# A change to a kernel

A Trainium2 kernel in Tile for eight cores. Each change is traced through the code before it is run; then its result is given, and at the end why.

## The inputs

From the reference program:

~~~python
D_MODEL = 1024
BATCH = 1
SEQ = 1024
DEPTH = 1
GLA_HEADS = 4
GLA_V = D_MODEL // 2
GLA_DV = GLA_V // GLA_HEADS
GLA_DK = GLA_DV // 2
GLA_QK = GLA_HEADS * GLA_DK
GLA_GATE_RANK = 16
GLA_GATE_NORMALIZER = 16.0
HGRN_HEADS = 4
HGRN_V = D_MODEL - GLA_V
HGRN_DV = HGRN_V // HGRN_HEADS
HGRN_DK = 128
HGRN_K = HGRN_HEADS * HGRN_DK
MIX_WIDTH = GLA_V + HGRN_V
CHUNK = 64
D_FF = 4 * D_MODEL
N_MOD = 6
EPS = 1e-6
IN_SPLITS = (GLA_QK, GLA_QK, GLA_V, GLA_GATE_RANK, GLA_V,
             HGRN_K, HGRN_K, HGRN_V, HGRN_V)
IN_WIDTH = sum(IN_SPLITS)
IN_OFFSETS = [int(o) for o in np.cumsum(IN_SPLITS)[:-1]]
kernel_name = "hymba_style_gla_hgrn2_adaln_layer"
_drawn_inputs = setup_float32
def setup_float32(seed: int = 0) -> dict:
    key = jax.random.key(0)
    ks = jax.random.split(key, 14)
    nrm = jax.random.normal
    f32 = jnp.float32
    return {
        "x": nrm(ks[0], (BATCH, SEQ, D_MODEL), f32),
        "c": nrm(ks[1], (BATCH, D_MODEL), f32),
        "w_ada": nrm(ks[2], (DEPTH, D_MODEL, N_MOD * D_MODEL), f32) * (D_MODEL ** -0.5),
        "b_ada": nrm(ks[3], (DEPTH, N_MOD * D_MODEL), f32) * 0.02,
        "w_in": nrm(ks[4], (DEPTH, D_MODEL, IN_WIDTH), f32) * (D_MODEL ** -0.5),
        "gla_gate_w2": nrm(ks[5], (DEPTH, GLA_GATE_RANK, GLA_QK), f32) * (GLA_GATE_RANK ** -0.5),
        "gla_gate_b2": nrm(ks[6], (DEPTH, GLA_QK), f32) * 0.02,
        "gla_norm_g": 1.0 + 0.02 * nrm(ks[7], (DEPTH, GLA_DV), f32),
        "hgrn_lb_logits": nrm(ks[8], (DEPTH + 1, HGRN_K), f32) * 0.1,
        "hgrn_norm_g": 1.0 + 0.02 * nrm(ks[9], (DEPTH, HGRN_DV), f32),
        "w_out": nrm(ks[10], (DEPTH, MIX_WIDTH, D_MODEL), f32) * (MIX_WIDTH ** -0.5),
        "w_mlp1": nrm(ks[11], (DEPTH, D_MODEL, D_FF), f32) * (D_MODEL ** -0.5),
        "w_mlp2": nrm(ks[12], (DEPTH, D_FF, D_MODEL), f32) * (D_FF ** -0.5),
        "final_norm_g": 1.0 + 0.02 * nrm(ks[13], (D_MODEL,), f32),
    }
def setup_float32(seed=0):
    import zlib
    import numpy as np
    out = dict(_drawn_inputs(seed))
    spreads = {}
    factors = {'gla_gate_b2': 8.0,
     'gla_norm_g': 8.0,
     'hgrn_lb_logits': 8.0,
     'hgrn_norm_g': 8.0,
     'final_norm_g': 2.838}
    for name, (base, spread) in spreads.items():
        noise = np.random.default_rng([zlib.crc32(name.encode()), seed]).standard_normal(out[name].shape)
        drawn = base * np.exp(spread * noise) if base else spread * noise
        out[name] = __import__('jax').numpy.asarray(drawn.astype(out[name].dtype))
    for name, factor in factors.items():
        out[name] = (out[name] * factor).astype(out[name].dtype)
    return out
def setup_inputs():
    return {k: jnp.asarray(v).astype(jnp.bfloat16) for k, v in setup_float32(0).items()}
~~~

## The kernel

This version passes the check below.

~~~python
import ml_dtypes
import numpy as np
import concourse.bass as bass
import concourse.tile as tile
from concourse import mybir
from concourse.expressions import smax, smin
from concourse.libnrt import get_dma_mask_from_physical, logical_to_physical_core_id
from concourse.replica_groups import PhysicalAddress
from contextlib import ExitStack
F32 = mybir.dt.float32
BF16 = mybir.dt.bfloat16
ACT = mybir.ActivationFunctionType
ALU = mybir.AluOpType
AX = mybir.AxisListType
ENG = mybir.EngineType
ALL = ("core_a", "core_b", "hbm")
GROUPS = [list(range(8))]
EPS = 1e-6
def input_shard_spec():
    return {
        "c": (None, ALL),
        "w_ada": (None, ALL, None),
    }
def _core_table():
    tab = np.zeros((8, 128, 8), np.float32)
    for r in range(8):
        h = float(r >= 4)
        g = 1.0 - h
        tab[r, :, 0] = h
        tab[r, :, 1] = g
        tab[r, :, 3] = -h
        tab[r, :, 4] = np.log(1.0 if h else 0.25)
        tab[r, :, 6] = 1.0 if h else 1.0 / 16.0
        tab[r, :, 7] = -tab[r, :, 6]
    return tab
def kernel(tc, ins, outs):
    nc = tc.nc
    out = outs[0]
    x, c, w_ada, b_ada = ins["x"], ins["c"], ins["w_ada"], ins["b_ada"]
    w_in, w2g, b2g = ins["w_in"], ins["gla_gate_w2"], ins["gla_gate_b2"]
    w_out, w_m1, w_m2 = ins["w_out"], ins["w_mlp1"], ins["w_mlp2"]
    core_tab = nc.inline_tensor(_core_table(), name="core_tab")
    mask_np = np.zeros((128, 64), np.float32)
    for s in range(128):
        mask_np[s, s % 64:] = 1.0
    cst_np = np.concatenate([np.eye(128, dtype=np.float32), mask_np], axis=1).astype(ml_dtypes.bfloat16)
    cst_d = nc.inline_tensor(cst_np, name="cst")
    pid = nc.partition_id(engines=[ENG.SP, ENG.Activation, ENG.Pool])
    mx = smax(pid - 4, 0)
    g = smin(smax(pid - 3, 0), 1)
    hd = pid - g * 4
    odd = pid % 2
    def at(v, hi):
        return nc.s_assert_within(v, 0, hi)
    with ExitStack() as st:
        per = st.enter_context(tc.tile_pool(name="per", bufs=1))
        psA = st.enter_context(tc.tile_pool(name="psA", bufs=1, space=bass.MemoryType.PSUM))
        early = per
        def bank(nm, tag, dt=F32):
            return psA.tile([128, 512 if dt == F32 else 1024], dt, name=nm, tag=tag)
        def ptile(sh, dt, nm, **kw):
            return per.tile(list(sh), dt, name=nm, **kw)
        mg0 = ptile([128, 8, 16], F32, "mg0")
        mg1 = ptile([128, 8, 32], F32, "mg1")
        mT = [ptile([128, 8, 64], BF16, f"mT{h}") for h in range(2)]
        h2x = [ptile([128, 2, 8, 64], BF16, f"h2x{h}") for h in range(2)]
        prx = [ptile([128, 8, 64], F32, f"prx{h}") for h in range(2)]
        xT = [[ptile([128, 8, 4, 64], BF16, f"xT{h}{b}") for b in range(2)] for h in range(2)]
        every = [ptile([128, 8, 512], BF16, f"every{h}") for h in range(2)]
        for e in every:
            nc.vector.memset(e[:], 0.0)
        ms = ExitStack()
        ms.enter_context(tc.manual_schedule(engines={ENG.PE, ENG.Activation, ENG.DVE, ENG.SP}))
        cx = ExitStack()
        cc = cx.enter_context(tc.collective(
            replica_groups=GROUPS, shared_outs=[mg0[:], mg1[:], mT[0][:], mT[1][:], *(t[:] for p in xT for t in p),
                                               *(t[:, 1] for t in h2x), *(t[:] for t in prx), *(e[:] for e in every)], sems=14))
        big = []
        def after(i, j, why):
            tc.add_manual_dep(
                i.ins, j.ins.name,
                mybir.DependencyInfo(mybir.DependencyClass.Sync, mybir.DependencyReason.DATA), reason=why)
        def load(dst, src, depth=3):
            i = nc.sync.dma_start(out=dst, in_=src)
            big.append(i)
            if len(big) > depth:
                after(i, big[-1 - depth], "limit the loads in flight")
            return i
        def wcols(off, n):
            return w_in[0, :, bass.ds(at(off, 3600 - n), n)].rearrange("(k p) f -> p k f", p=128)
        xo = ptile([128, 1024], BF16, "xo")
        nc.sync.dma_start(out=xo[0:64, :], in_=x[0, bass.ds(at(pid * 64, 448), 64), :])
        nc.scalar.dma_start(out=xo[64:128, :], in_=x[0, bass.ds(at(pid * 64 + 512, 960), 64), :])
        c_t = ptile([128, 1], BF16, "c_t")
        nc.sync.dma_start(out=c_t[:], in_=c[0, :].rearrange("(p o) -> p o", o=1))
        wa0 = ptile([128, 2048], BF16, "wa0", tag="wa0")
        cst = ptile([128, 192], BF16, "cst")
        nc.sync.dma_start(out=cst[:], in_=cst_d[:, :])
        ident, mask = cst[:, 0:128], cst[:, 128:192]
        wlr = ptile([128, 8, 16], BF16, "wlr")
        nc.sync.dma_start(out=wlr[:], in_=w_in[0, :, 1024:1040].rearrange("(k p) f -> p k f", p=128))
        nc.sync.dma_start(out=wa0[:], in_=w_ada[0, :, 0:2048])
        tab = ptile([128, 8], F32, "tab")
        nc.gpsimd.dma_start(out=tab[:], in_=core_tab[bass.ds(pid, 1), :, :].rearrange("o p f -> (o p) f"))
        w2t = ptile([16, 128], BF16, "w2t")
        b2t = ptile([1, 128], BF16, "b2t")
        nc.gpsimd.memset(w2t[:], 0.0)
        nc.gpsimd.memset(b2t[:], 0.0)
        nc.gpsimd.dma_start(out=w2t[:, 0:64], in_=w2g[0, :, bass.ds(at(hd * 64, 192), 64)])
        nc.gpsimd.dma_start(out=b2t[:, 0:64], in_=b2g[:, bass.ds(at(hd * 64, 192), 64)])
        bada_t = ptile([48, 128], BF16, "bada_t")
        nc.gpsimd.dma_start(out=bada_t[:], in_=b_ada[0, :].rearrange("(j p) -> j p", p=128))
        wz = ptile([128, 8, 128], BF16, "wz")
        wq = ptile([128, 8, 128], BF16, "wq")
        wv = ptile([128, 8, 128], BF16, "wv")
        wg = ptile([128, 8, 128], BF16, "wg")
        nc.sync.dma_start(out=wz[:], in_=wcols(pid * 128 + 1552, 128))
        nc.sync.dma_start(out=wq[:, :, 0:64], in_=wcols(pid * 64 + mx * 64 + g * 1296, 64))
        nc.sync.dma_start(out=wq[:, :, 64:128], in_=wcols(pid * 64 + mx * 64 + g * 1104 + 256, 64))
        lbl = ptile([128, 2], BF16, "lbl")
        ng = ptile([128, 2], BF16, "ng")
        for i in range(2):
            nc.sync.dma_start(
                out=lbl[:, i:i + 1],
                in_=ins["hgrn_lb_logits"][i, bass.ds(at(hd * 128, 384), 128)].rearrange("(p o) -> p o", o=1))
        nc.sync.dma_start(out=ng[:, 0:1], in_=ins["gla_norm_g"][0, :].rearrange("(p o) -> p o", o=1))
        nc.sync.dma_start(out=ng[:, 1:2], in_=ins["hgrn_norm_g"][0, :].rearrange("(p o) -> p o", o=1))
        flagH, flagG = tab[:, 0:1], tab[:, 1:2]
        ones = ptile([128, 128], BF16, "ones")
        nc.vector.memset(ones[:], 1.0)
        ones1 = ptile([1, 512], BF16, "ones1")
        nc.vector.memset(ones1[:], 1.0)
        epsc = ptile([128, 1], F32, "epsc")
        nc.vector.memset(epsc[:], EPS)
        scz = []
        for h in range(2):
            z = ptile([128, 4, 128], BF16, f"scz{h}")
            nc.vector.memset(z[:], 0.0)
            scz.append(z)
        warm = ptile([128, 512], BF16, "warm")
        nc.vector.memset(warm[:], 1.0)
        nc.scalar.preload_act_table_set("natural_log_exp_and_others")
        xs = ptile([128, 2], F32, "xs")
        sj = ptile([128, 1024], BF16, "sj")
        ct = ptile([128, 1], F32, "ct")
        nc.scalar.activation(sj[:, 0:512], xo[:, 0:512], ACT.Square, accum_out=xs[:, 0:1])
        nc.vector.scalar_tensor_tensor(sj[:, 512:], xo[:, 512:], 1.0, xo[:, 512:], ALU.mult, ALU.mult, accum_out=xs[:, 1:2])
        xr = ptile([128, 1], F32, "xr")
        nc.vector.tensor_tensor(xr[:], xs[:, 0:1], xs[:, 1:2], ALU.add)
        nc.scalar.activation(ct[:], c_t[:], ACT.Exp, scale=-1.0)
        nc.vector.tensor_scalar(ct[:], ct[:], 1.0, None, op0=ALU.add)
        nc.vector.reciprocal(ct[:], ct[:])
        cs = ptile([128, 1], BF16, "cs")
        nc.vector.tensor_tensor(cs[:], c_t[:], ct[:], ALU.mult)
        nc.scalar.activation(xr[:], xr[:], ACT.Ln, scale=1.0 / 1024, bias=epsc[:])
        nc.scalar.activation(xr[:], xr[:], ACT.Exp, scale=-0.5)
        xn = ptile([128, 1024], BF16, "xn")
        nc.vector.tensor_scalar(xn[:], xo[:], xr[:], None, op0=ALU.mult)
        pslr = bank("pslr", "p3", BF16)
        plv = pslr[:].rearrange("p (k c) -> p k c", k=8)
        for k in range(8):
            nc.tensor.transpose(plv[0:16, k, :], wlr[:, k, :], ident)
        lrT = ptile([16, 8, 128], BF16, "lrT")
        nc.scalar.copy(lrT[:], plv[0:16])
        pst = bank("pst", "p0", BF16)
        ptv = pst[:].rearrange("p (k c) -> p k c", k=8)
        for k in range(8):
            nc.tensor.transpose(ptv[:, k, :], xn[:, k * 128:(k + 1) * 128], ident)
        xnT = [ptile([128, 8, 64], BF16, f"xnT{h}") for h in range(2)]
        nc.vector.tensor_copy(xnT[0][:], ptv[:, :, 0:64])
        nc.vector.tensor_scalar(w2t[:], w2t[:], tab[0:16, 1:2], None, op0=ALU.mult)
        nc.vector.tensor_scalar(b2t[:], b2t[:], tab[0:1, 1:2], None, op0=ALU.mult)
        nc.scalar.copy(xnT[1][:], ptv[:, :, 64:128])
        psm = bank("psm", "p4")
        for j in range(16):
            nc.tensor.matmul(psm[:, j:j + 1], wa0[:, j * 128:(j + 1) * 128], cs[:], start=True, stop=True)
        mp0 = ptile([128, 16], F32, "mp0")
        nc.vector.tensor_copy(mp0[:], psm[:, 0:16])
        inc = cc.remote_dma_broadcast_einops(mg0[:], mp0[:], remote_sem=cc.sems[0], repeat="R p f -> S p R f")
        cc.wait_inc(cc.sems[0], inc, acquire=[mg0[:]])
        for h in range(2):
            for b in range(2):
                inc = cc.remote_dma_broadcast_einops(
                    xT[h][b][:].rearrange("p r k c -> p r (k c)"), xnT[h][:, b * 4:b * 4 + 4, :].rearrange("p k c -> p (k c)"),
                    remote_sem=cc.sems[4 + 2 * h + b], repeat="R p f -> S p R f")
                cc.wait_inc(cc.sems[4 + 2 * h + b], inc, acquire=[xT[h][b][:]])
        psb = bank("psb", "p5", BF16)
        nc.tensor.transpose(psb[:, 0:48], bada_t[:], ident[0:48, 0:48])
        bad = ptile([128, 48], F32, "bad")
        nc.vector.tensor_copy(bad[:], psb[:, 0:48])
        wze = ptile([128, 8, 128], BF16, "wze")
        for hh in range(2):
            psz = bank(f"psz{hh}", f"p{6 + hh}")
            pzv = psz[:].rearrange("p (k c) -> p k c", k=4)
            for k in range(4):
                nc.tensor.matmul(pzv[:, k, :], lrT[:, hh * 4 + k, :], w2t[:], start=True, stop=True)
            nc.vector.scalar_tensor_tensor(wze[:, hh * 4:hh * 4 + 4, :], wz[:, hh * 4:hh * 4 + 4, :], flagH, pzv, ALU.mult, ALU.add)
        xoT = ptile([128, 8, 128], BF16, "xoT")
        pso = bank("pso", "p1", BF16)
        pov = pso[:].rearrange("p (k c) -> p k c", k=8)
        for k in range(8):
            nc.tensor.transpose(pov[:, k, :], xo[:, k * 128:(k + 1) * 128], ident)
        nc.scalar.copy(xoT[:], pov)
        def warmup(n):
            wm = bank(f"wm{len(warmed)}", "p5")
            warmed.append(n)
            for i in range(n):
                nc.tensor.matmul(wm[:], ones[:], warm[:], start=True, stop=True)
        warmed = []
        warmup(6)
        mod0 = ptile([128, 16], F32, "mod0")
        nc.vector.tensor_reduce(mod0[:], mg0[:].rearrange("p r j -> p j r"), axis=AX.X, op=ALU.add)
        nc.vector.tensor_tensor(mod0[:], mod0[:], bad[:, 0:16], ALU.add)
        m_i = nc.vector.tensor_scalar(mod0[:, 8:16], mod0[:, 8:16], 1.0, None, op0=ALU.add)
        after(load(wv[:], wcols(pid * 128 + g * 1552 + 512, 128)), m_i, "behind the gather")
        load(wg[:], wcols(pid * 128 + g * 1536 + 1040, 128))
        grow = ptile([128, 512], BF16, "grow")
        for b in range(2):
            nc.sync.dma_start(
                out=grow[b * 64:(b + 1) * 64, :],
                in_=ins["final_norm_g"][b * 512:(b + 1) * 512].rearrange("(o f) -> o f", o=1).to_broadcast([64, 512]))
        wa1 = []
        for i in range(2):
            t = ptile([128, 2048], BF16, f"wa1_{i}")
            load(t[:], w_ada[0, :, 2048 + i * 2048:4096 + i * 2048])
            wa1.append(t)
        wo = [ptile([128, 4, 1024], BF16, f"wo{i}", tag=f"wo{i}") for i in range(2)]
        for i in range(4):
            load(wo[i // 2][:, (i % 2) * 2:(i % 2) * 2 + 2, :], w_out[0, i * 256:(i + 1) * 256, :].rearrange("(k p) f -> p k f", p=128))
        xm = [[ptile([128, 4, 512], BF16, f"xm{h}{b}") for b in range(2)] for h in range(2)]
        def x_mod(h):
            for k in range(8):
                b, i = k // 4, k % 4
                d = xm[h][b][:, i, :].rearrange("p (r c) -> p r c", r=8)
                if i == 1:
                    nc.scalar.activation(d, xT[h][b][:, :, i, :], ACT.Identity, scale=mod0[:, 8 + k:9 + k], bias=mod0[:, k:k + 1])
                else:
                    nc.vector.tensor_scalar(d, xT[h][b][:, :, i, :], mod0[:, 8 + k:9 + k], mod0[:, k:k + 1], op0=ALU.mult, op1=ALU.add)
        k4 = ptile([128, 8], F32, "k4")
        lb, ck, ab, nck, gain = (k4[:, i:i + 1] for i in range(5))
        def consts():
            lf32 = ptile([128, 2], F32, "lf32")
            nc.vector.tensor_copy(lf32[:], lbl[:])
            lm = ptile([128, 1], F32, "lm")
            nc.vector.tensor_tensor(lm[:], lf32[:, 0:1], lf32[:, 1:2], ALU.max)
            nc.vector.tensor_scalar(lf32[:], lf32[:], lm[:], None, op0=ALU.subtract)
            nc.scalar.activation(lf32[:], lf32[:], ACT.Exp)
            gf = ptile([128, 2], F32, "gf")
            nc.vector.tensor_copy(gf[:], ng[:])
            nc.vector.tensor_tensor(gf[:, 0:1], gf[:, 0:1], flagG, ALU.mult)
            nc.vector.scalar_tensor_tensor(gain, gf[:, 1:2], flagH, gf[:, 0:1], ALU.mult, ALU.add)
            ls = ptile([128, 1], F32, "ls")
            nc.vector.tensor_tensor(ls[:], lf32[:, 0:1], lf32[:, 1:2], ALU.add)
            nc.vector.reciprocal(ls[:], ls[:])
            nc.vector.scalar_tensor_tensor(lb, lf32[:, 0:1], ls[:], flagH, ALU.mult, ALU.mult)
            nc.vector.scalar_tensor_tensor(ck, lf32[:, 1:2], ls[:], flagH, ALU.mult, ALU.mult)
            nc.vector.tensor_tensor(ab, lb, flagG, ALU.add)
            nc.vector.tensor_scalar(nck, ck, -1.0, None, op0=ALU.mult)
        zp, qp, gp, vp = [None] * 2, [None] * 2, [None] * 2, [None] * 2
        def proj(w, h, nm, tag, bias=None):
            ps = bank(f"ps_{nm}{h}", tag)
            for k in range(8):
                nc.tensor.matmul(ps[:], w[:, k, :], xm[h][k // 4][:, k % 4, :], start=(k == 0), stop=(k == 7 and bias is None))
            if bias is not None:
                nc.tensor.matmul(ps[:], bias[:], ones1[:], start=False, stop=True)
            return ps
        def proj_v(h, rows, tag):
            if rows[0] == 0:
                vp[h] = bank(f"vp{h}", tag)
            for r in rows:
                for k in range(8):
                    nc.tensor.matmul(vp[h][:, r * 128:(r + 1) * 128], xm[h][k // 4][:, k % 4, r * 128:(r + 1) * 128], wv[:, k, :], start=(k == 0), stop=(k == 7))
        def sb(nm, h, dt=BF16, sh=(128, 512)):
            return ptile(sh, dt, f"{nm}{h}")
        SG, W, WG, LF, CUM, EP, EM, RHO, QR, KR, KT, V, U = ([None, None] for _ in range(13))
        mids = ptile([128, 17], F32, "mids")
        def z_a(h):
            SG[h] = sb("sg", h, F32)
            W[h] = sb("w", h, F32)
            nc.scalar.activation(SG[h][:], zp[h][:], ACT.Abs)
            nc.scalar.activation(SG[h][:], SG[h][:], ACT.Exp, scale=-1.0)
            nc.scalar.activation(SG[h][:], SG[h][:], ACT.Ln, bias=1.0)
        def z_w(h):
            nc.vector.scalar_tensor_tensor(W[h][:], zp[h][:], 0.0, SG[h][:], ALU.min, ALU.subtract)
        def z_b(h):
            LF[h] = sb("lf", h, F32)
            nc.scalar.activation(SG[h][:], W[h][:], ACT.Exp)
            nc.scalar.activation(LF[h][:], SG[h][:], ACT.Ln, scale=ck, bias=ab)
        def z_wg(h):
            WG[h] = sb("wgt", h, F32)
            nc.vector.tensor_scalar(WG[h][:], W[h][:], flagG, None, op0=ALU.mult)
        def z_scan(h):
            CUM[h] = sb("cum", h, F32)
            init = 0.0 if h == 0 else CUM[0][:, 511:512]
            nc.vector.tensor_tensor_scan(CUM[h][:], LF[h][:], WG[h][:], init, ALU.add, ALU.add)
            cv = CUM[h][:].rearrange("p (n c) -> p n c", c=64)
            mid = cv[:, :, 31:32]
            nc.vector.tensor_tensor(LF[h][:].rearrange("p (n c) -> p n c", c=64), cv, mid.to_broadcast([128, 8, 64]), ALU.subtract)
            nc.gpsimd.tensor_copy(mids[:, 1 + h * 8:9 + h * 8].unsqueeze(2), mid)
            RHO[h] = sb("rho", h, F32, (128, 8))
            lo = 1 - h
            nc.gpsimd.tensor_tensor(RHO[h][:, lo:8], mids[:, 1 + h * 8 + lo:9 + h * 8], mids[:, h * 8 + lo:8 + h * 8], ALU.subtract)
        def z_em(h):
            EM[h] = sb("em", h)
            nc.scalar.activation(EM[h][:], LF[h][:], ACT.Exp, scale=tab[:, 7:8])
            lo = 1 - h
            nc.scalar.activation(RHO[h][:, lo:8], RHO[h][:, lo:8], ACT.Exp, scale=tab[:, 6:7])
        def z_ep(h):
            EP[h] = sb("ep", h)
            nc.scalar.activation(EP[h][:], LF[h][:], ACT.Exp, scale=tab[:, 6:7], bias=tab[:, 4:5])
        def k_ts(h):
            KR[h] = sb("kr", h)
            nc.gpsimd.tensor_scalar(KR[h][:], SG[h][:], nck, ck, op0=ALU.mult, op1=ALU.add)
        def k_a(h):
            nc.vector.scalar_tensor_tensor(KR[h][0:64, :], qp[h][64:128, :], tab[0:64, 1:2], KR[h][0:64, :], ALU.mult, ALU.add)
        def sigm(dst, src, scale):
            t = ptile([128, 512], F32, f"sgm_{dst.tensor.name}", tag="sgm", bufs=2)
            nc.scalar.activation(t[:], src, ACT.Exp, scale=scale)
            nc.scalar.activation(t[:], t[:], ACT.Ln, bias=1.0)
            nc.scalar.activation(dst, t[:], ACT.Exp, scale=-1.0)
        def q_act(h):
            QR[h] = sb("qr", h)
            sigm(QR[h][:], qp[h][:], tab[:, 3:4])
        def q_pre(h):
            nc.vector.tensor_tensor(QR[h][:], QR[h][:], qp[h][:], ALU.mult)
        def k_fin(h):
            nc.vector.tensor_tensor(KR[h][:], KR[h][:], EM[h][:], ALU.mult)
        def q_fin(h):
            nc.vector.tensor_tensor(QR[h][:], QR[h][:], EP[h][:], ALU.mult)
        def v_evac(h, eng):
            V[h] = sb("v", h, BF16, (128, 4, 128))
            eng(V[h][:], vp[h][:].rearrange("p (r c) -> p r c", c=128))
        def g_act(h):
            U[h] = sb("u", h)
            sigm(U[h][:], gp[h][:], -1.0)
        def g_mul(h):
            nc.vector.tensor_tensor(U[h][:], U[h][:], gp[h][:], ALU.mult)
        ktv = [None, None]
        def kt_pe(h):
            ktp = bank(f"ktp{h}", ("p2", "p6")[h], BF16)
            ktv[h] = ktp[:, 0:512].rearrange("p (r c) -> p r c", c=128)
            for r in range(4):
                nc.tensor.transpose(ktv[h][:, r, :], KR[h][:, r * 128:(r + 1) * 128], ident)
        def kt_ev(h, eng):
            KT[h] = sb("kt", h, BF16, (128, 4, 128))
            eng(KT[h][:], ktv[h])
        scv = [None, None]
        def sc_pe(h):
            scp = bank(f"scp{h}", f"p{6 + h}")
            scv[h] = scp[:, 0:256].rearrange("p (r c) -> p r c", c=64)
            for n in range(8):
                lo = (n % 2) * 64
                nc.tensor.matmul(scv[h][lo:lo + 64, n // 2, :], KR[h][:, n * 64:n * 64 + 64], QR[h][:, n * 64:n * 64 + 64], start=True, stop=True)
        def sc_ev(h):
            for lo in (0, 64):
                nc.vector.tensor_tensor(scz[h][lo:lo + 64, :, lo:lo + 64], scv[h][lo:lo + 64], mask[lo:lo + 64].unsqueeze(1).to_broadcast([64, 4, 64]), ALU.mult)
        up = [None, None]
        def u_pe(h):
            up[h] = []
            for par in range(2):
                lo = par * 64
                ub = bank(f"up{h}{par}", (("p4", "p0"), ("p5", "p0"))[h][par])
                uv = ub[:].rearrange("p (r c) -> p r c", c=128)
                for i in range(4):
                    nc.tensor.matmul(uv[:, i, :], KT[h][lo:lo + 64, i, :], V[h][lo:lo + 64, i, :], start=True, stop=True)
                up[h].append(uv)
        op = [None, None]
        Q = [None]
        TT = [[None] * 8, [None] * 8]
        def chain(h, fill):
            for n in range(8):
                u = up[h][n % 2][:, n // 2, :]
                Qn = ptile([128, 128], F32, f"Q{h}{n}", tag="Q", bufs=6)
                if h == 0 and n == 0:
                    nc.vector.tensor_copy(Qn[:], u)
                else:
                    T = ptile([128, 128], BF16, f"T{h}{n}", tag="T", bufs=8)
                    last = h == 1 and n == 7
                    if not last:
                        nc.vector.scalar_tensor_tensor(Qn[:], Q[0], RHO[h][:, n:n + 1], u, ALU.mult, ALU.add)
                    if n % 2 == 0 or n == 7:
                        nc.vector.tensor_scalar(T[:], Q[0], RHO[h][:, n:n + 1], None, op0=ALU.mult)
                    else:
                        nc.gpsimd.tensor_scalar(T[:], Q[0], RHO[h][:, n:n + 1], None, op0=ALU.mult)
                    TT[h][n] = T
                Q[0] = Qn[:]
                if n in fill:
                    fill[n]()
        def intra(h):
            op[h] = bank(f"op{h}", ("p2", "p4")[h])
            for i in range(4):
                nc.tensor.matmul(op[h][:, i * 128:i * 128 + 128], V[h][:, i, :], scz[h][:, i, :], start=(i == 0), stop=False)
        def inter(h):
            for n in range(8):
                if TT[h][n] is not None:
                    nc.tensor.matmul(op[h][:, n * 64:n * 64 + 64], TT[h][n][:], QR[h][:, n * 64:n * 64 + 64], start=False, stop=(n == 7))
        SQ = [None, None]
        def norm_a(h):
            SQ[h] = sb("sq", h)
            nc.scalar.activation(SQ[h][:], op[h][:], ACT.Square)
        def norm_u(h):
            nc.vector.scalar_tensor_tensor(U[h][:], op[h][:], gain, U[h][:], ALU.mult, ALU.mult)
        ssp = [None, None]
        mix = [None, None]
        def norm_pe(h):
            ssp[h] = bank(f"ssp{h}", "p0")
            nc.tensor.matmul(ssp[h][:], ones[:], SQ[h][:], start=True, stop=True)
        def norm_ln(h):
            nc.scalar.activation(W[h][:], ssp[h][:], ACT.Ln, scale=1.0 / 128, bias=epsc[:])
            nc.scalar.activation(SQ[h][:], W[h][:], ACT.Exp, scale=-0.5)
        def norm_b(h):
            mix[h] = nc.vector.tensor_tensor(U[h][:], U[h][:], SQ[h][:], ALU.mult)
            inc = cc.remote_dma_broadcast_einops(
                mT[h][:], U[h][:].rearrange("p (s f) -> p s f", s=8), remote_sem=cc.sems[2 + h], rearrange="R p S f -> S p R f")
            cc.wait_inc(cc.sems[2 + h], inc, acquire=[mT[h][:]])
        mod1 = ptile([128, 32], F32, "mod1")
        def mod_part():
            psm1 = bank("psm1", "p1")
            for j in range(32):
                nc.tensor.matmul(psm1[:, j:j + 1], wa1[j // 16][:, (j % 16) * 128:(j % 16 + 1) * 128], cs[:], start=True, stop=True)
            return psm1
        def mod_send(psm1):
            mp1 = ptile([128, 32], F32, "mp1")
            nc.scalar.copy(mp1[:], psm1[:, 0:32])
            inc = cc.remote_dma_broadcast_einops(mg1[:], mp1[:], remote_sem=cc.sems[1], repeat="R p f -> S p R f")
            cc.wait_inc(cc.sems[1], inc, acquire=[mg1[:]])
        def mod_fin():
            nc.vector.tensor_reduce(mod1[:], mg1[:].rearrange("p r j -> p j r"), axis=AX.X, op=ALU.add)
            nc.vector.tensor_tensor(mod1[:], mod1[:], bad[:, 16:48], ALU.add)
            nc.vector.tensor_scalar(mod1[:, 16:24], mod1[:, 16:24], 1.0, None, op0=ALU.add)
        x1T = ptile([128, 8, 128], F32, "x1T")
        s2, ssq, ypv = [None, None], [None, None], [[None, None], [None, None]]
        def out_pe(h, b):
            yp = bank(f"yp{h}{b}", (("p2", "p1"), ("p3", "p4"))[h][b])
            yv = yp[:, 0:256].rearrange("p (m c) -> p m c", m=4)
            for m in range(4):
                for k in range(8):
                    lo = (b * 4 + m) * 128
                    nc.tensor.matmul(yv[:, m, :], wo[k // 4][:, k % 4, lo:lo + 128], mT[h][:, k, :], start=(k == 0), stop=(k == 7))
            ypv[h][b] = yv
        def out_x(h, b):
            rs = slice(h * 64, h * 64 + 64)
            if b == 0:
                s2[h] = ptile([128, 8, 64], BF16, f"s2{h}")
            for i in range(4):
                m = b * 4 + i
                nc.vector.scalar_tensor_tensor(x1T[:, m, rs], ypv[h][b][:, i, :], mod1[:, m:m + 1], xoT[:, m, rs], ALU.mult, ALU.add)
            nc.scalar.activation(s2[h][:, b * 4:b * 4 + 4, :], x1T[:, b * 4:b * 4 + 4, rs], ACT.Square)
        def out_ss(h):
            ssq[h] = bank(f"ssq{h}", ("p6", "p0")[h])
            for m in range(8):
                nc.tensor.matmul(ssq[h][:, 0:64], ones[:], s2[h][:, m, :], start=(m == 0), stop=(m == 7))
        r2 = [None, None]
        def out_ln(h):
            r2[h] = ptile([128, 64], F32, f"r2{h}")
            nc.scalar.activation(r2[h][:], ssq[h][:, 0:64], ACT.Ln, scale=1.0 / 1024, bias=epsc[:])
            nc.scalar.activation(r2[h][:], r2[h][:], ACT.Exp, scale=-0.5)
        def out_norm(h):
            rs = slice(h * 64, h * 64 + 64)
            hn = ptile([128, 8, 64], F32, f"hn{h}", tag=("wv", "wg")[h])
            nc.vector.tensor_tensor(hn[:], x1T[:, :, rs], r2[h][:].unsqueeze(1).to_broadcast([128, 8, 64]), ALU.mult)
            for m in range(8):
                d, sc, sh = h2x[h][:, 0, m, :], mod1[:, 16 + m:17 + m], mod1[:, 8 + m:9 + m]
                if m % 3 == 1:
                    nc.scalar.activation(d, hn[:, m, :], ACT.Identity, scale=sc, bias=sh)
                else:
                    nc.vector.tensor_scalar(d, hn[:, m, :], sc, sh, op0=ALU.mult, op1=ALU.add)
        def pair_send(dst, src, sem):
            for arm in tc.SwitchCoreId([ENG.Pool]):
                peer = logical_to_physical_core_id(arm.logical ^ 1, arm.node_id_4)
                m = get_dma_mask_from_physical(arm.pa.phys, peer)
                assert m == 0xFFFF
                pa = PhysicalAddress.from_phys(peer, node_id=arm.node_id_4)
                cc.remote_dma(dst, src, remote_sem=cc.sems[sem], pid=pa.pnc, routing_id=pa.rid, dma_engine_mask=m)
            cc.wait_inc(cc.sems[sem], 16, acquire=[dst])
        uh = []
        nb = [0]
        def mlp1(h, js, sides):
            pu = bank(f"pu{nb[0]}", ("p2", "p1", "p6", "p2", "p2", "p1", "p6", "p3")[nb[0]])
            n = 64 * len(sides)
            pv = pu[:].rearrange("p (j c) -> p j c", c=n)
            lo = sides[0] * 64
            for jj, j in enumerate(js):
                for k in range(8):
                    nc.tensor.matmul(pv[:, jj, :], w1[j // 2][:, k, (j % 2) * 128:(j % 2 + 1) * 128],
                                     h2x[h][:, sides[0]:sides[-1] + 1, k, :], start=(k == 0), stop=(k == 7))
            ur = ptile([128, 512], BF16, f"ur{nb[0]}", tag=f"kt{nb[0] % 2}")
            nb[0] += 1
            nc.scalar.activation(ur[:], pu[:], ACT.Relu)
            uv = ur[:].rearrange("p (j c) -> p j c", c=n)
            nc.vector.tensor_tensor(uh[h][:, js[0]:js[-1] + 1, lo:lo + n], uv, uv, ALU.mult)
        def mlp2(dst, h, j, m, lo, n, start, stop):
            nc.tensor.matmul(dst, w2[j // 2][:, j % 2, m * 128:(m + 1) * 128], uh[h][:, j, lo:lo + n], start=start, stop=stop)
        pw = []
        xp = []
        def gated(h, b, src, eng):
            for i in range(4):
                m = b * 4 + i
                if eng is nc.scalar:
                    nc.scalar.activation(pw[h][:, m, :], src[:, i, :], ACT.Copy, scale=mod1[:, 24 + m:25 + m])
                else:
                    nc.vector.tensor_scalar(pw[h][:, m, :], src[:, i, :], mod1[:, 24 + m:25 + m], None, op0=ALU.mult)
        x2T = []
        sq2 = []
        ssf = []
        pf = []
        def fin_x(h):
            nc.vector.tensor_tensor(xp[h][:], x1T[:, :, h * 64:h * 64 + 64], prx[h][:], ALU.add)
        def fin_ev(h, m, src):
            nc.vector.scalar_tensor_tensor(x2T[h][:, m, :], src, mod1[:, 24 + m:25 + m], xp[h][:, m, :], ALU.mult, ALU.add)
        def fin_sq(h, lo, n):
            nc.scalar.activation(sq2[h][:, lo:lo + n, :], x2T[h][:, lo:lo + n, :], ACT.Square)
        def fin_pe(h, m):
            for o in (0, 64):
                nc.tensor.matmul(ssf[h][o:o + 64, 0:1], sq2[h][:, m, :], ones[:, 0:1], start=(m == 0), stop=(m == 7))
            o = (m // 4) * 64
            nc.tensor.transpose(pf[h][o:o + 64, (m % 4) * 128:(m % 4 + 1) * 128], x2T[h][:, m, :], ident)
        fin = [None, None]
        def fin_out(h):
            rf = ptile([128, 1], F32, f"rf{h}")
            nc.scalar.activation(rf[:], ssf[h][:, 0:1], ACT.Ln, scale=1.0 / 1024, bias=epsc[:])
            nc.scalar.activation(rf[:], rf[:], ACT.Exp, scale=-0.5)
            fin[h] = ptile([128, 512], BF16, f"fin{h}", tag=f"kr{h}")
            nc.vector.scalar_tensor_tensor(fin[h][:], pf[h][:, 0:512], rf[:], grow[:], ALU.mult, ALU.mult)
        def gather(h):
            for arm in tc.SwitchCoreId([ENG.Pool]):
                rank = arm.logical % 8
                node = arm.node_id_4
                base = arm.logical - rank
                root = logical_to_physical_core_id(base, node)
                if rank == 0:
                    nc.gpsimd.tensor_copy(every[h][:, 0, :], fin[h][:])
                    inbound = 0
                    for src in range(1, 8):
                        m = get_dma_mask_from_physical(logical_to_physical_core_id(base + src, node), root)
                        inbound += bin(m).count("1")
                    cc.wait_inc(cc.sems[12 + h], inbound, acquire=[every[h][:]])
                else:
                    pa = PhysicalAddress.from_phys(root, node_id=node)
                    cc.remote_dma(
                        every[h][:, rank, :], fin[h][:], remote_sem=cc.sems[12 + h], pid=pa.pnc, routing_id=pa.rid,
                        dma_engine_mask=get_dma_mask_from_physical(arm.pa.phys, root))
            for b in range(2):
                nc.sync.dma_start(
                    out=out[0, h * 512:(h + 1) * 512, b * 512:(b + 1) * 512].rearrange("(r j) f -> j r f", j=64),
                    in_=every[h][b * 64:(b + 1) * 64, :, :])
        dve, act = nc.vector.tensor_copy, nc.scalar.copy
        x_mod(0)
        zp[0] = proj(wze, 0, "z", "p4", b2t)
        qp[0] = proj(wq, 0, "q", "p6")
        x_mod(1)
        consts()
        z_a(0)
        z_w(0)
        z_wg(0)
        z_b(0)
        k_ts(0)
        proj_v(0, (0, 1, 2, 3), "p0")
        v_evac(0, act)
        q_act(0)
        z_scan(0)
        k_a(0)
        zp[1] = proj(wze, 1, "z", "p5", b2t)
        gp[0] = proj(wg, 0, "g", "p3")
        z_em(0)
        k_fin(0)
        z_ep(0)
        q_pre(0)
        kt_pe(0)
        kt_ev(0, dve)
        q_fin(0)
        z_a(1)
        u_pe(0)
        sc_pe(0)
        g_act(0)
        qp[1] = proj(wq, 1, "q", "p7")
        chain(0, {1: lambda: sc_ev(0)})
        intra(0)
        inter(0)
        psm1 = mod_part()
        norm_a(0)
        g_mul(0)
        norm_u(0)
        norm_pe(0)
        norm_ln(0)
        z_w(1)
        mod_send(psm1)
        z_wg(1)
        norm_b(0)
        w1 = []
        for i in range(8):
            t = ptile([128, 8, 256], BF16, f"w1_{i}")
            load(t[:], w_m1[0, :, bass.ds(at(odd * 2048 + i * 256, 3840), 256)].rearrange("(k p) f -> p k f", p=128))
            w1.append(t)
        w2 = []
        for i in range(8):
            t = ptile([128, 2, 1024], BF16, f"w2_{i}", tag=("xT00", "xT01", "xT10", "xT11", "wa1_0", "wa1_1", "xm10", "xm11")[i])
            i_ld = load(t[:], w_m2[0, bass.ds(at(odd * 2048 + i * 256, 3840), 256), :].rearrange("(k p) f -> p k f", p=128))
            if i == 0:
                after(i_ld, mix[0], "let the exchange pass")
            w2.append(t)
        z_b(1)
        k_ts(1)
        proj_v(1, (0, 1, 2, 3), "p1")
        gp[1] = proj(wg, 1, "g", "p3")
        z_scan(1)
        q_act(1)
        k_a(1)
        z_em(1)
        v_evac(1, act)
        k_fin(1)
        kt_pe(1)
        z_ep(1)
        q_pre(1)
        kt_ev(1, dve)
        u_pe(1)
        mod_fin()
        out_pe(0, 0)
        q_fin(1)
        out_x(0, 0)
        sc_pe(1)
        out_pe(0, 1)
        out_x(0, 1)
        g_act(1)
        out_ss(0)
        out_ln(0)
        def norm0():
            out_norm(0)
            pair_send(h2x[0][:, 1], h2x[0][:, 0], 8)
        chain(1, {3: norm0, 5: lambda: sc_ev(1)})
        uh[:] = [ptile([128, 16, 128], BF16, f"uh{h}", tag=f"xm0{h}") for h in range(2)]
        intra(1)
        mlp1(0, range(0, 8), (0,))
        inter(1)
        norm_a(1)
        g_mul(1)
        norm_u(1)
        mlp1(0, range(8, 16), (0,))
        norm_pe(1)
        norm_ln(1)
        norm_b(1)
        for q in range(2):
            mlp1(0, range(q * 8, q * 8 + 8), (1,))
        def ya_pe(b):
            y = bank(f"ya{b}", ("p5", "p7")[b])
            yv = y[:].rearrange("p (m c) -> p m c", c=128)
            for i in range(4):
                for j in range(16):
                    mlp2(yv[:, i, :], 0, j, b * 4 + i, 0, 128, j == 0, j == 15)
            gated(0, b, yv[:, :, 64:128], nc.scalar)
            ya.append(yv)
        pw[:] = [ptile([128, 8, 64], F32, f"pw{h}", tag=f"sg{h}") for h in range(2)]
        xp[:] = [ptile([128, 8, 64], F32, f"xp{h}", tag=f"cum{h}") for h in range(2)]
        ya = []
        ya_pe(0)
        for b in range(2):
            out_pe(1, b)
            out_x(1, b)
        ya_pe(1)
        out_ss(1)
        out_ln(1)
        out_norm(1)
        pair_send(h2x[1][:, 1], h2x[1][:, 0], 9)
        pair_send(prx[0][:], pw[0][:], 10)
        for q in range(2):
            mlp1(1, range(q * 8, q * 8 + 8), (0,))
        mlp1(1, range(0, 8), (1,))
        x2T[:] = [ptile([128, 8, 64], BF16, f"x2T{h}", tag=("wa0", "wz")[h]) for h in range(2)]
        sq2[:] = [ptile([128, 8, 64], BF16, f"sq2{h}", tag=f"s2{h}") for h in range(2)]
        fin_x(0)
        for m in range(8):
            fin_ev(0, m, ya[m // 4][:, m % 4, 0:64])
        for q in range(2):
            fin_sq(0, q * 4, 4)
        mlp1(1, range(8, 16), (1,))
        for b in range(2):
            y = bank(f"yc{b}", ("p4", "p0")[b])
            yv = y[:, 0:256].rearrange("p (m c) -> p m c", c=64)
            for i in range(4):
                for j in range(16):
                    mlp2(yv[:, i, :], 1, j, b * 4 + i, 64, 64, j == 0, j == 15)
            if b == 0:
                ssf[:] = [bank(f"ssf{h}", "p6") for h in range(2)]
                pf[:] = [bank(f"pf{h}", "p3", BF16) for h in range(2)]
                for m in range(8):
                    fin_pe(0, m)
                fin_out(0)
            gated(1, b, yv, (nc.scalar, nc.vector)[b])
        pair_send(prx[1][:], pw[1][:], 11)
        gather(0)
        for b in range(4):
            yb = bank(f"yb{b}", ("p2", "p1")[b % 2])
            for i in range(2):
                for j in range(16):
                    mlp2(yb[:, i * 64:(i + 1) * 64], 1, j, 2 * b + i, 0, 64, j == 0, j == 15)
            if b == 0:
                fin_x(1)
            for i in range(2):
                fin_ev(1, 2 * b + i, yb[:, i * 64:(i + 1) * 64])
            fin_sq(1, 2 * b, 2)
            if b >= 2:
                fin_pe(1, 2 * b - 4)
                fin_pe(1, 2 * b - 3)
        for m in range(4, 8):
            fin_pe(1, m)
        fin_out(1)
        gather(1)
        cx.close()
        ms.close()
~~~

## The check

Each version is built for the chip and then run in the instruction-level simulator with its race detector on. The run must end, and the outputs must be finite and agree with the reference within bounds. A version can fail by a data race, a semaphore race, a deadlock, NaN or inf, wrong values, a read of memory that it has not written, or a refusal by the build. The simulator fills memory that was never written with NaN and refuses most reads of bytes that still belong to an earlier tile. Tile gives a tile its slot at its first write; tiles of one tag take their slots in the order in which the code first writes them, while other ready work may be reordered; a deadlock over slots is found when the kernel is built. The race detector takes semaphore waits and drains, with what follows from them, as order. Queue order serves between TensorE's matmuls and transposes, except in the row-tile case below; on another engine it does not order a compute instruction's write after an earlier compute instruction's read, whatever the distance. It also counts as data races, when nothing orders them, two engines on one PSUM bank and 32-partition quadrant, reads included; two matmuls from different row tiles of one tiling mode into one bank and quadrant; and two Pool instructions in which different Q7 cores both read or both write the same 16 partitions, the cores being counted from each operand's start partition. A wait on an engine's compute instruction covers its earlier compute instructions. Most reads of SBUF or PSUM bytes last written under another tensor's name are refused, padding included.

## Change 1, to the kernel above

~~~diff
--- before.py
+++ after.py
@@ -67,8 +67,7 @@
         prx = [ptile([128, 8, 64], F32, f"prx{h}") for h in range(2)]
         xT = [[ptile([128, 8, 4, 64], BF16, f"xT{h}{b}") for b in range(2)] for h in range(2)]
         every = [ptile([128, 8, 512], BF16, f"every{h}") for h in range(2)]
-        for e in every:
-            nc.vector.memset(e[:], 0.0)
+        nc.vector.memset(every[0][:], 0.0)
         ms = ExitStack()
         ms.enter_context(tc.manual_schedule(engines={ENG.PE, ENG.Activation, ENG.DVE, ENG.SP}))
         cx = ExitStack()
@@ -415,7 +414,7 @@
             cc.wait_inc(cc.sems[2 + h], inc, acquire=[mT[h][:]])
         mod1 = ptile([128, 32], F32, "mod1")
         def mod_part():
-            psm1 = bank("psm1", "p1")
+            psm1 = bank("psm1", "p4")
             for j in range(32):
                 nc.tensor.matmul(psm1[:, j:j + 1], wa1[j // 16][:, (j % 16) * 128:(j % 16 + 1) * 128], cs[:], start=True, stop=True)
             return psm1
@@ -472,10 +471,11 @@
                 assert m == 0xFFFF
                 pa = PhysicalAddress.from_phys(peer, node_id=arm.node_id_4)
                 cc.remote_dma(dst, src, remote_sem=cc.sems[sem], pid=pa.pnc, routing_id=pa.rid, dma_engine_mask=m)
+        def pair_wait(dst, sem):
             cc.wait_inc(cc.sems[sem], 16, acquire=[dst])
         uh = []
         nb = [0]
-        def mlp1(h, js, sides):
+        def mlp1(h, js, sides, mid=None):
             pu = bank(f"pu{nb[0]}", ("p2", "p1", "p6", "p2", "p2", "p1", "p6", "p3")[nb[0]])
             n = 64 * len(sides)
             pv = pu[:].rearrange("p (j c) -> p j c", c=n)
@@ -484,6 +484,8 @@
                 for k in range(8):
                     nc.tensor.matmul(pv[:, jj, :], w1[j // 2][:, k, (j % 2) * 128:(j % 2 + 1) * 128],
                                      h2x[h][:, sides[0]:sides[-1] + 1, k, :], start=(k == 0), stop=(k == 7))
+                if mid is not None and jj == 3:
+                    mid()
             ur = ptile([128, 512], BF16, f"ur{nb[0]}", tag=f"kt{nb[0] % 2}")
             nb[0] += 1
             nc.scalar.activation(ur[:], pu[:], ACT.Relu)
@@ -608,60 +610,68 @@
         k_a(1)
         z_em(1)
         v_evac(1, act)
+        g_act(1)
         k_fin(1)
+        q_pre(1)
+        z_ep(1)
+        mod_fin()
+        for b in range(2):
+            out_pe(0, b)
         kt_pe(1)
-        z_ep(1)
-        q_pre(1)
+        out_x(0, 0)
         kt_ev(1, dve)
+        out_x(0, 1)
         u_pe(1)
-        mod_fin()
-        out_pe(0, 0)
-        q_fin(1)
-        out_x(0, 0)
-        sc_pe(1)
-        out_pe(0, 1)
-        out_x(0, 1)
-        g_act(1)
         out_ss(0)
         out_ln(0)
+        q_fin(1)
+        sc_pe(1)
         def norm0():
             out_norm(0)
             pair_send(h2x[0][:, 1], h2x[0][:, 0], 8)
-        chain(1, {3: norm0, 5: lambda: sc_ev(1)})
+        chain(1, {1: norm0, 4: lambda: sc_ev(1)})
+        pair_wait(h2x[0][:, 1], 8)
+        intra(1)
         uh[:] = [ptile([128, 16, 128], BF16, f"uh{h}", tag=f"xm0{h}") for h in range(2)]
-        intra(1)
         mlp1(0, range(0, 8), (0,))
         inter(1)
         norm_a(1)
         g_mul(1)
         norm_u(1)
-        mlp1(0, range(8, 16), (0,))
-        norm_pe(1)
-        norm_ln(1)
-        norm_b(1)
+        def ss1():
+            norm_pe(1)
+            norm_ln(1)
+            norm_b(1)
+        mlp1(0, range(8, 16), (0,), mid=ss1)
         for q in range(2):
             mlp1(0, range(q * 8, q * 8 + 8), (1,))
-        def ya_pe(b):
+        def ya_pe(b, mid=None):
             y = bank(f"ya{b}", ("p5", "p7")[b])
             yv = y[:].rearrange("p (m c) -> p m c", c=128)
             for i in range(4):
                 for j in range(16):
                     mlp2(yv[:, i, :], 0, j, b * 4 + i, 0, 128, j == 0, j == 15)
+                if i == 1 and mid is not None:
+                    mid()
             gated(0, b, yv[:, :, 64:128], nc.scalar)
             ya.append(yv)
         pw[:] = [ptile([128, 8, 64], F32, f"pw{h}", tag=f"sg{h}") for h in range(2)]
         xp[:] = [ptile([128, 8, 64], F32, f"xp{h}", tag=f"cum{h}") for h in range(2)]
         ya = []
-        ya_pe(0)
         for b in range(2):
             out_pe(1, b)
             out_x(1, b)
+        def ss2():
+            out_ss(1)
+            out_ln(1)
+            out_norm(1)
+            pair_send(h2x[1][:, 1], h2x[1][:, 0], 9)
+            nc.vector.memset(every[1][:], 0.0)
+        ya_pe(0, mid=ss2)
         ya_pe(1)
-        out_ss(1)
-        out_ln(1)
-        out_norm(1)
-        pair_send(h2x[1][:, 1], h2x[1][:, 0], 9)
         pair_send(prx[0][:], pw[0][:], 10)
+        pair_wait(h2x[1][:, 1], 9)
+        pair_wait(prx[0][:], 10)
         for q in range(2):
             mlp1(1, range(q * 8, q * 8 + 8), (0,))
         mlp1(1, range(0, 8), (1,))
@@ -687,9 +697,10 @@
                 fin_out(0)
             gated(1, b, yv, (nc.scalar, nc.vector)[b])
         pair_send(prx[1][:], pw[1][:], 11)
+        pair_wait(prx[1][:], 11)
         gather(0)
         for b in range(4):
-            yb = bank(f"yb{b}", ("p2", "p1")[b % 2])
+            yb = bank(f"yb{b}", ("p2", "p1", "p5", "p7")[b])
             for i in range(2):
                 for j in range(16):
                     mlp2(yb[:, i * 64:(i + 1) * 64], 1, j, 2 * b + i, 0, 64, j == 0, j == 15)
~~~

### Trace

1. The hunks, in order.
   - The entry memset covers only `every[0]`.
   - `psm1` moves from bank tag p1 to p4.
   - `pair_send` is split, and its wait becomes `pair_wait` (semaphores 8 to 11).
   - `mlp1` gains `mid`, called after jj == 3.
   - In half 1, `g_act(1)`, `q_pre(1)`, `mod_fin` and both `out_pe(0, b)` move up; `q_fin(1)` and `sc_pe(1)` move down; the fills of chain(1) become 1 and 4.
   - `ss1` (norm_pe, norm_ln, norm_b) runs inside the second `mlp1`.
   - `ya_pe` gains `mid`. `ss2` holds the half-1 norm, send 9 and the memset of `every[1]`. `out_pe(1, b)` now precedes `ya_pe(0)`.
   - Waits 9 and 10 follow send 10, and wait 11 stays behind send 11.
   - The `yb` banks become p2, p1, p5, p7.

2. Bank p4. Its holders are zp0, psm, up00, the new psm1, op1, yp11 and yc0. `mod_part()` comes after chain(0), whose DVE ops read all of up00. `mod_send(psm1)` copies columns 0 to 31 out before `intra(1)` writes op1. For h=1 the table `(("p4","p0"),("p5","p0"))` gives p5 and p0, so up10 does not use p4. The new holder has an ordinary release.

3. Does the earlier `out_pe(0, b)` collide with `kt_pe(1)`? yp00 takes p2 after op0, which `norm_u(0)` read. yp01 takes p1 after vp1, which `v_evac(1, act)` read just above. `("p2", "p6")[h]` puts ktp1 on p6, free since `sc_ev(0)`. ssq0 then needs p6 freed by `kt_ev(1, dve)`, which stands before `out_ss(0)`. scp1 on p7 needs the qp1 reads of q_act, k_a and q_pre, all earlier. No cycle of slots exists.

4. Values in half 1. `q_pre(1)` follows `q_act(1)`. `q_fin(1)` follows both `q_pre(1)` and `z_ep(1)`, and `sc_pe(1)` follows `q_fin(1)`. `k_fin(1)` precedes `kt_pe(1)`. `mod_fin()` fills mod1 before `out_x(0, 0)` reads it, and mg1 was acquired in `mod_send`. In chain(1), n=1 calls norm0, after `out_ln(0)` wrote r2; n=4 calls `sc_ev(1)`, before `intra(1)` reads scz. The operands have their final values.

5. `mid` inside `mlp1`. After jj=3 of pu1 (p1), `norm_pe(1)` writes ssp1 on p0. up11 on p0 was last read in chain(1), and SQ[1] is written by `norm_a(1)` above. The groups of pu1 for jj 0 to 3 have stopped, and the interposed matmul is in another bank. The same holds in `ya_pe(0, mid=ss2)`: after i=1 and j=15, `out_ss(1)` writes ssq1 on p0, whose holder ssp1 was read by `norm_ln(1)`.

6. The split waits. Can a read precede the wait? h2x[0][:,1] is first read by `mlp1(0, ..., (1,))`, after `pair_wait(h2x[0][:, 1], 8)`. h2x[1][:,1] and prx[0] are read after waits 9 and 10; prx[1] is read by `fin_x(1)` after wait 11. Each semaphore receives one transfer and a wait of 16, so no other increment can satisfy it. Both peers send before they wait, so the pair cannot block itself.

7. Banks at the tail. yb2 on p5 follows ya0, and yb3 on p7 follows ya1. Their readers `gated(0, b, ...)` and `fin_ev(0, m, ...)` are traced before. pu indices 0 to 7 still total eight calls, matching the eight-entry tuple.

8. `every[1]`. The memset is a DVE bf16 write in SBUF, which is legal. On non-root cores it supplies every byte that the final `nc.sync.dma_start(... in_=every[h]...)` reads, so nothing unwritten is read. On the root it precedes `nc.gpsimd.tensor_copy(every[h][:, 0, :], fin[h][:])` and the wait on `cc.sems[12 + h]`. Local ordering is sound.

9. Who else writes the root's `every[1]`? Every rank 1 to 7 runs `cc.remote_dma(every[h][:, rank, :], fin[h][:], ...)` into it. The old memset stood before `tc.collective(... shared_outs=[... every ...])`, so entry into the collective covered it. The new one stands far inside. What makes core 5's send wait for core 0's memset? Core 5's fin[1] needs the mT[1] exchange, mod1 and its pair exchange with core 4.

10. Tracing core 0's contribution to core 5: its last one is the mT[1] broadcast in `norm_b(1)`, called from `ss1`. The memset is later on core 0's DVE, after `out_norm(1)` in `ss2`. Sends 9, 10 and 11 of core 0 go only to `arm.logical ^ 1`, which is core 1. Cores 4 and 5 exchange only with each other and never with 0 or 1. `gather(0)` makes core 5 send, and it receives nothing from the root. So no chain leads from the memset to core 5's write of `every[1][:, 5, :]`, nor to those of cores 2, 3, 4, 6 and 7.

11. Could core 1 be covered? Send 9 is traced before the memset and does not wait for it. Core 0's sends 10 and 11 read pw written by ACT or DVE. pw[1] with b=1 is written by DVE `gated` after the memset, so wait 11 on core 1 may cover it. That leaves cores 2 to 7 uncovered.

12. Could a ready signal of the collective come later than the memset? The printed code declares the shared outputs once, at entry, and nothing after the memset announces readiness. How the builder places such signals is not printed, which leaves some doubt. In time the memset is many matmuls earlier than the gather, so values would probably be right. The detector, however, counts order through semaphores and not distance.

13. Weighing: banks, tags, waits and values of the reordering all close. The one open place is the root's `nc.vector.memset(every[1][:], 0.0)` against the remote writes of cores 2 to 7 into the same bytes. Nothing shown orders them, and this holds on every schedule. The forecast is a data race on `every[1]`. The remaining chance of passing rests on an unseen ready signal, or on a detector that does not compare across cores.

Verdict before the run: it fails with a data race (chance of passing: 30 in 100).

### Result

The version failed with a data race.

~~~text
concourse.bass_interp.WorkerRaceCondition: Worker process crashed during simulation: 1 (exit code 1)
Worker 1 raised bass_rust.RaceCondition: Multi-core race on every1_118: prior op issued by core 0, current op issued by core 3 (detected on core 0)
WRITE(every1_118) without proper synchronization with prior op WRITE(every1_118) which is core 0 DVE instruction #135, but this WRITE is only synchronized with core 0 DVE instructions through #117.
Prior Instruction I-2436 : DVE Memset out=[dt.uint32@every1_118_set:[[2048, 128], [1, 2048]]] mode=Const constant=0  update:S[DVE_88]++1 layer=timed_kernel
Current Instruction I-4791 :  PL RemoteDMAHostgenTriggerAnt wait:S[monotonic_255]>=R[Pool_monotonic_255_cnt] out=[dt.bfloat16@every1_118_set+1536:[[4096, 128], [1, 512]]] in=[dt.bfloat16@fin1_4780_set:[[512, 128], [1, 512]]] local_sem_update=SyncUpdate(sync_type='semaphore', id=137, ant_name='DMAHOSTGEN2_88', update_mode='sem-add-imm', update_value=16, update_reg=None) dma_engine_masks=[65535] alu_ops=[0] n_srcs=[1] n_dsts=[1] dst_core_ids=[4] dst_routing_ids=[0] dst_write_sems=[114] dst_write_sem_names=['collective_13_88'] src_core_ids=[256] src_read_sems=[256] src_read_sem_names=['']  layer= [cut]
Prior Instruction Traceback:
File "kernel.py", line 670, in kernel
ya_pe(0, mid=ss2)
File "kernel.py", line 655, in ya_pe
mid()
File "kernel.py", line 669, in ss2
nc.vector.memset(every[1][:], 0.0)
Current Instruction Traceback:
File "kernel.py", line 718, in kernel
gather(1)
File "kernel.py", line 542, in gather
cc.remote_dma(
~~~

## Trying a fix

Steps 9 and 10 found it. Core 0's DVE instruction #135 is the memset of `every[1]` in `ss2`; the gather send of core 3 is ordered only through core 0's DVE #117, the product in `norm_b(1)`. The memset has to precede that product, whose broadcast reaches every core.

~~~diff
--- before.py
+++ after.py
@@ -642,4 +642,5 @@
             norm_pe(1)
             norm_ln(1)
+            nc.vector.memset(every[1][:], 0.0)
             norm_b(1)
         mlp1(0, range(8, 16), (0,), mid=ss1)
@@ -667,5 +668,4 @@
             out_norm(1)
             pair_send(h2x[1][:, 1], h2x[1][:, 0], 9)
-            nc.vector.memset(every[1][:], 0.0)
         ya_pe(0, mid=ss2)
         ya_pe(1)
~~~

The mT[1] broadcast waits for the DVE product, so it covers the memset queued before it. Every core waits for all 16 increments of mT[1] before `out_pe(1, b)`, on which its fin[1] and its send into the root rest. The memset touches no bank, no slot and no count of the collective's semaphores. The remaining risk is a fault in the reordered half 1 or in the split waits that the race hid; the traced steps make that small. Chance of passing: 88 in 100.

The patched version passed the check.

The run confirms the patched order and that no fault behind the race stops the check; it does not prove each hunk of the change alone, and the patched version was not run on a chip. It cures the fault: every remote writer's push now follows the memset. It gives up the memset's place in `ss2`, so the multiply of `norm_b(1)` queues behind it on DVE. Right after `norm_b(0)` should serve too (not run).

## Why change 1 failed

The deciding rule comes from the message: a write that another core pushes into a buffer needs synchronization with the owner's earlier write of the same bytes, and distance in the program gives none. Before the change both tensors were cleared ahead of the collective that lists them in `shared_outs`, so its entry covered the memsets.

On a chip only the checker objects: core 3's push comes after its own long MLP tail, far behind the memset, though no semaphore guarantees that (not run).

The trace in hindsight. The forecast was right, and by the right cause; steps 9 and 10 decided it. Step 12's doubt about an unseen ready signal after the memset is settled, at least for core 3: none orders its write. Step 13's doubt whether the detector compares across cores is settled too. Step 11's view that wait 11 may cover core 1 stays untested, since the message names core 3. The trace named no second fault, and the patched version showed none.

To carry over. When the initialization of a buffer that peers push into is moved past the entry of the collective, look for a later transfer from the owning core that itself waits for the initialization or for a later compute instruction of the same engine, and that each writing core waits for before its push, directly or through a chain of other cores' transfers; an exchange with one neighbour that passes nothing on does not cover the others.
